# A change to a kernel

A Trainium2 kernel in raw Bass. Each change is traced through the code before it is run; then its result is given, and at the end why.

## The inputs

From the reference program:

~~~python
D_MODEL = 1024
BATCH = 1
SEQ = 512
DEPTH = 2
D_RNN = 1024
RNN_BLOCKS = 16
RNN_BLOCK = D_RNN // RNN_BLOCKS
CONV_WIDTH = 4
LRU_C = 8.0
N_HEADS = 16
QK_NOPE = 64
QK_ROPE = 32
V_HEAD = 64
Q_LORA = 384
KV_LORA = 256
ROPE_THETA = 10000.0
Q_BLOCK = 128
D_MIX = N_HEADS * V_HEAD
IN_WIDTH = 2 * D_RNN + Q_LORA + KV_LORA + QK_ROPE + 2 * D_MIX
D_FF = 3 * D_MODEL
FFN_CONV_WIDTH = 3
ALPHA = (2 * DEPTH) ** 0.25
BETA = (8 * DEPTH) ** -0.25
EPS = 1e-6
NEG_INF = -1e30
HY_WIDTH = D_MODEL // 4
HY_GROUPS = 4
ATT_WIDTH = D_MODEL // 2
ATT_HEADS = 4
ATT_HEAD_DIM = ATT_WIDTH // (2 * ATT_HEADS)
POOL_WINDOWS = (2, 4, 8, 16)
POOL_WIDTH = D_MODEL - HY_WIDTH - ATT_WIDTH
POOL_GROUP = POOL_WIDTH // len(POOL_WINDOWS)
IN_WIDTH_2 = 3 * HY_WIDTH + 3 * ATT_WIDTH + POOL_WIDTH
ROPE_THETA_2 = 500000.0
ROPE_DIM = ATT_HEAD_DIM // 4
HY_EMB = 33
HY_BANDS = (HY_EMB - 1) // 2
HY_FILTER_HIDDEN = 64
HY_DECAY_TARGET = 1e-2
HY_FAST_DECAY = 0.3
HY_SLOW_DECAY = 1.5
HY_SHIFT = 0.0
def setup_inputs(seed=0):
    out = dict(first_inputs(seed))
    for name, value in second_inputs(seed + 1).items():
        if name != "x":
            out[name + "_2"] = value
    return out
def setup_inputs(seed=0):
    import zlib
    import numpy as np
    out = dict(_drawn_inputs(seed))
    spreads = {}
    factors = {'gx_b': 8.0,
     'ga_b': 27.099,
     'q_norm_g': 8.0,
     'kv_norm_g': 8.0,
     'ffn_conv_b': 3.672,
     'hy_conv_b_2': 3.948,
     'hy_fb1_2': 6.194,
     'hy_freq1_2': 5.392,
     'hy_fb2_2': 4.656,
     'hy_freq2_2': 5.101,
     'att_lq1_2': 7.924,
     'att_lk1_2': 5.522,
     'att_lk2_2': 11.13,
     'att_subln_g_2': 3.466,
     'pool_b_2': 7.706,
     'pool_scale_2': 4.454,
     'moe_bgc_2': 7.952,
     'moe_bgf_2': 25.298,
     'ple_bg_2': 26.165,
     'att_lq2_2': 4.401}
    for name, (base, spread) in spreads.items():
        noise = np.random.default_rng([zlib.crc32(name.encode()), seed]).standard_normal(out[name].shape)
        drawn = base * np.exp(spread * noise) if base else spread * noise
        out[name] = jnp.asarray(drawn.astype(out[name].dtype))
    for name, factor in factors.items():
        out[name] = (out[name] * factor).astype(out[name].dtype)
    return out
~~~

## The kernel

This version passes the check below. Parts that the changes do not touch are left out, as marked.

~~~python
from contextlib import ExitStack
import numpy as np
import concourse.bass as bass
from concourse import mybir
F32 = mybir.dt.float32
F32R = mybir.dt.float32r
I32 = mybir.dt.int32
ALU = mybir.AluOpType
ACT = mybir.ActivationFunctionType
AXX = mybir.AxisListType.X
ds = bass.ds
P = 128
S = 512
D = 1024
DEPTH = 2
HEAD = 1
C8 = D // P
# ... lines 18 to 22 left out
FC = FF // P
SCALE1 = float((NOPE + ROPE) ** -0.5)
EPS1 = 1e-6
PAIRS = HEADS // 2
# ... lines 27 to 59 left out
    at, out = 0, {}
# ... lines 61 to 70 left out
        self.sem, self.n, self.off = sem, 0, 0
# ... lines 72 to 92 left out
    def at(self, name, kb, shape, dt=F32):
        size = int(np.prod(shape[1:])) * 4
        off = self.base + int(kb * 1024)
        assert off + size <= self.end, (name, off + size - self.end)
        return self.nc.alloc_sbuf_tensor_at(name, shape, dt, offset=off)
class Shared:
    def __init__(self, nc, mem, ps):
        self.ps = ps
        self.xh = mem.at("xh", 0, [P, C8, S], F32R)
        self.xl = mem.at("xl", 16, [P, C8, S], F32R)
        self.ring = mem.at("ring", 32, [P, RAW, 8 * P])
        self.wh = mem.at("wh", 48, [P, SPLIT, 8, P], F32R)
        self.wl = mem.at("wl", 56, [P, SPLIT, 8, P], F32R)
# ... lines 106 to 114 left out
def split_unit(g, nc, sem, sh, slot, split_slot, n, apart=None):
    g.sem_inc(sem["w_turn"], 1)
    raw = sh.ring[:, slot, :]
    hi, lo = (t.rearrange("p a b -> p (a b)") for t in apart or (sh.wh[:, split_slot, :, :], sh.wl[:, split_slot, :, :]))
    nc.gpsimd.tensor_scalar(hi, raw, 1.0, 0.0, ALU.mult, ALU.add).then_inc(sem["w_hi"], 1)
    g.wait_ge(sem["w_hi"], n + 1)
    nc.gpsimd.tensor_tensor(lo, raw, hi, ALU.subtract).then_inc(sem["w_split"], 1)
def stream_units(sp, sem, ring, d_w, first, start, stop):
    u = start
    while u < stop:
        turns = (stop - u) // RAW
        if u % RAW or not turns:
            sp.wait_ge(sem["w_split"], u + 1)
# ... lines 128 to 130 left out
        with sp.Fori(0, turns) as i:
            for j in range(RAW):
                sp.wait_ge(sem["w_split"], i * RAW + (u + j + 1))
                load_unit(sp, sem, ring, d_w, j, i * RAW + (first + u + j + RAW))
        u += turns * RAW
def split_units(g, nc, sem, sh, start, stop):
    def split(n, arrived, slot, split_slot):
        if arrived is not None:
            g.wait_ge(sem[f"w_in{slot}"], arrived)
        g.wait_ge(sem["unit_done"], n + 1)
# ... lines 141 to 160 left out
def three(nc, out, wh, wl, xh, xl, first, last, **kw):
    nc.tensor.matmul(out, wh, xh, start=first, stop=False, **kw)
    nc.tensor.matmul(out, wh, xl, start=False, stop=False, **kw)
    return nc.tensor.matmul(out, wl, xh, start=False, stop=last, **kw)
def unit_products(pe, nc, sem, sh, xh, xl, bank, n, parity, first=True, last=True, ready=None, order=range(8), apart=None):
    pe.wait_ge(sem["w_split"], n + 1)
    wh, wl = apart or (sh.wh[:, parity, :, :], sh.wl[:, parity, :, :])
    for k in order:
        if ready is not None and k in ready:
            pe.wait_ge(sem[ready[k][0]], ready[k][1])
        mm = three(nc, bank, wh[:, k, :], wl[:, k, :], xh[:, k, :], xl[:, k, :],
# ... lines 172 to 186 stand in the diff
    return at
def shifted_norm(nc, sem, sh, r, z0, x0, t0, ident, ones_c, ones_d, eps, eps_copy, gain, shift, sqb, sqa, za, tk, of_x):
    ps, z, xh, xl = sh.ps, sh.z, sh.xh, sh.xl
    ps_shift, ps_res, ps_acc, ps_sum, ps_sq = ps[:, 4, :], ps[:, 5, :], ps[:, 6, :], ps[:, 7, :], ps[:, 4, :]
# ... lines 191 to 193 left out
    class Tensor:
        def first_mean(self, pe):
            pe.wait_ge(sem["z_ready"], z0 + 1)
            nc.tensor.matmul(ps_shift, ones_c, z[:, 0, :], start=True, stop=True).then_inc(sem["shift_mm"], 1)
        def sums(self, pe, filling=lambda step: None):
# ... lines 199 to 209 left out
            pe.wait_ge(sem["z_ready"], z0 + C8)
# ... lines 211 to 221 left out
    class Vector:
        def before(self, dve, do, m):
# ... lines 224 to 229 left out
            V.scalar_tensor_tensor(z[:, m, :], xl[:, m, :], ALPHA, ps_res, ALU.mult, ALU.add).then_inc(sem["t_taken"], 1)
# ... lines 231 to 233 left out
        def add(self, dve, do, m, bank):
            V = nc.vector
            if of_x and m < 2:
                V.scalar_tensor_tensor(z[:, m, :], z[:, m, :], ALPHA, bank, ALU.mult, ALU.add).then_inc(sem["z_ready"], 1)
            else:
                V.tensor_tensor(z[:, m, :], z[:, m, :], bank, ALU.add).then_inc(sem["z_ready"], 1)
            dve.wait_ge(sem["z_ready"], z0 + m + 1)
# ... lines 241 to 246 left out
            elif m == 2:
                do(V.tensor_tensor(ps_acc, za, z[:, m, :], ALU.add))
            elif m == C8 - 2:
                V.tensor_tensor(za, z[:, m, :], ps_acc, ALU.add).then_inc(sem["za_ready"], 1)
            elif 2 < m < C8 - 2:
# ... lines 252 to 277 left out
    class Scalar:
        def residual(self, act, m):
            if m:
                act.wait_ge(sem["t_taken"], t0 + m)
            nc.scalar.activation(ps_res, xh[:, m, :], ACT.Copy, scale=ALPHA).then_inc(sem["t_ready"], 1)
        def root_there(self, act):
            nc.scalar.activation(eps_copy, eps, ACT.Sqrt).then_inc(sem["sqrt_there"], 1)
        def squares(self, act, m):
            if m < 2:
                act.wait_ge(sem["zs_ready"], 2 * r + m + 1)
            else:
                act.wait_ge(sem["z_ready"], z0 + m + 1)
                act.wait_ge(sem["sq_acc"], r * (C8 - 2) + (m - 2 if m > 2 else 1))
            nc.scalar.activation(sqb[:, m % 2, :], z[:, m, :], ACT.Square).then_inc(sem["sq_part"], 1)
        def root(self, act):
            act.wait_ge(sem["var_ready"], r + 1)
            nc.scalar.activation(std, var, ACT.Sqrt, bias=eps).then_inc(sem["std_there"], 1)
# ... lines 295 to 301 stand in the diff
            if m:
                g.wait_ge(sem["sq_part"], r * C8 + m + 1)
            if m == 1:
                nc.gpsimd.tensor_tensor(sqa, sqb[:, 0, :], sqb[:, 1, :], ALU.add).then_inc(sem["sq_acc"], 1)
# ... lines 306 to 308 left out
        def low_parts(self, g):
            for k in range(C8):
                g.wait_ge(sem["xa_ready"], x0 + k + 1)
                nc.gpsimd.tensor_tensor(xl[:, k, :], z[:, k, :], xh[:, k, :], ALU.subtract).then_inc(sem["x_ready"], 1)
    return Tensor(), Vector(), Scalar(), Pool()
def entry_sums(nc, sem, sh, r, x0, ident, ones_d, bias, shift_b, eps, sqb, sqa, tk):
    ps, z = sh.ps, sh.z
    ps_bias, ps_sums, ps_sq, ps_sq7, ps_delta = ps[:, 7, 256:256 + C8], ps[:, 1, 0:4 * C8], ps[:, 3, 0:4], ps[:, 2, 0:4], ps[:, 4, :]
    delta, square, var, std, rstd, part = (tk[:, n, :] for n in range(6))
    class Tensor:
        def mean_bias(self, pe):
            nc.tensor.matmul(ps_bias, ones_d, bias, start=True, stop=True).then_inc(sem["bias_mm"], 1)
        def sums(self, pe):
# ... lines 322 to 325 left out
            for k in range(C8):
                pe.wait_ge(sem["xa_ready"], x0 + k + 1)
# ... lines 328 to 336 left out
    class Vector:
        def shift(self, dve, do):
            V = nc.vector
            dve.wait_ge(sem["bias_mm"], 1)
            do(V.reduce_sum(part[:, 0:1], ps_bias, AXX))
            do(V.tensor_scalar(shift_b, bias, part[:, 0:1], None, ALU.subtract))
# ... lines 343 to 354 left out
    class Scalar:
        def rows(self, act, gain, zn):
            def square(k):
                act.wait_ge(sem["xa_ready"], x0 + k + 1)
# ... lines 359 to 361 left out
            for k in range(C8 + 1):
                if k < C8:
                    act.wait_ge(sem["zn_ready"], zn + k + 1)
                    nc.scalar.activation(z[:, k, :], z[:, k, :], ACT.Identity, scale=gain(k), bias=shift_b[:, k:k + 1]
                                         ).then_inc(sem["xa_ready"], 1)
# ... lines 367 to 369 left out
            nc.scalar.activation(std, var, ACT.Sqrt, bias=eps).then_inc(sem["std_there"], 1)
# ... lines 371 to 380 left out
def entry_norm(nc, sem, sh, ident, par, g0, b0, tk):
    ps, z, xh, xl = sh.ps, sh.z, sh.xh, sh.xl
# ... lines 383 to 388 left out
        V = nc.vector
# ... lines 390 to 393 left out
            V.tensor_tensor(z[:, k, :], z[:, k, :], ps_rstd, ALU.mult).then_inc(sem["in_rows"], 1)
            if k + 2 < C8:
                do(V.tensor_tensor(z[:, k + 2, :], z[:, k + 2, :], ps_delta, ALU.subtract))
    def scalar(act):
# ... lines 398 to 411 stand in the diff
def reduce_angle(dve, nc, step, r, ang, n):
    step.step(dve, nc.vector.tensor_scalar(n, ang, 1.0 / TWO_PI, MAGIC, ALU.mult, ALU.add))
    step.step(dve, nc.vector.tensor_scalar(n, n, -MAGIC, None, ALU.add))
    step.step(dve, nc.vector.scalar_tensor_tensor(r, n, -PI2_A, ang, ALU.mult, ALU.add))
# ... lines 416 to 418 left out
def first_block(nc, mem, sh, d_x, d_pos, d_cst, d_w, d_gw, d_par, d_par2):
    with ExitStack() as ctx:
        ps, xh, xl = sh.ps, sh.xh, sh.xl
        at = mem.at
# ... lines 423 to 458 left out
        sqa = at("sqa", 180, [P, S])
        za = at("za", 182, [P, S])
        ones_c = at("ones_c", 203.1875, [P, P])
# ... lines 462 to 468 stand in the diff
                 "kpe_ready", "dve_step", "ang_ready", "sin_ready", "abs_ready", "expl_ready", "lru_ready", "half_ready",
                 "gate_mm", "gate_sig", "a_ready", "th_ready", "w1_ready", "m2_ready", "mu_ready", "g_ready", "rnn_done",
                 "v_mm", "v_ready", "q_mm", "k_mm", "qn_ready", "qr_ready", "k_ready", "s_mm", "nmax_ready", "p_ready",
                 "t_mm", "pt_ready", "pn_ready", "y_mm", "y_taken", "merged", "gb_sig", "ga_sig",
                 "ff_tap", "ff_conv", "ff_gelu", "ff_done", "bias_mm"])
        sem, sem_range = sems(nc, ctx, names)
# ... lines 475 to 478 left out
        def col(layer, name, k=0):
            return one(pars[layer], k + PAR1[name][0])
# ... lines 481 to 502 left out
        norms = [shifted_norm(nc, sem, sh, 2 * layer + n, (2 * layer + n) * C8, (2 * layer + n) * C8, layer * C8, ident, ones_c[:, :],
                              ones_d[:, :], eps[:, 3:4], eps[:, 2:3],
                              lambda k, layer=layer, n=n: col(layer, f"ln{n + 1}_g", k), lambda k, layer=layer, n=n: col(layer, f"ln{n + 1}_b", k),
# ... lines 506 to 510 left out
        with nc.Block() as block:
            @block.sync
            def _(sp):
# ... lines 514 to 531 left out
                for layer in range(DEPTH):
                    at = counts(layer, PER1)
                    gates_from = U_X // 2
                    if layer:
                        stream_units(sp, sem, sh.ring, d_w, 0, layer * U1, layer * U1 + gates_from)
                        sp.wait_ge(sem["x_ready"], at("x_ready", 0))
# ... lines 538 to 550 left out
            def _(g):
# ... lines 552 to 560 left out
                g.wait_ge(sem["w_split"], 1)
                nc.gpsimd.tensor_tensor(lo, raw, hi, ALU.subtract).then_inc(sem["w_split"], 1)
# ... lines 563 to 583 left out
            def _(pe):
                pe.sem_inc(sem["unit_done"], SPLIT)
                for layer in range(DEPTH):
                    at = counts(layer, PER1)
                    def unit(bank, n, parity, xh=sh.xh, xl=sh.xl, **kw):
                        unit_products(pe, nc, sem, sh, xh, xl, bank, at("w_split", n), parity, **kw)
                    if layer:
                        two_units(pe, nc, sem, sh, xh, xl, (ps[:, 0, :], ps[:, 1, :]), layer * U1, 0, at("x_ready", -C8))
                    for u in range(2 if layer else 0, U_X):
                        if u >= 4:
                            pe.wait_ge(sem["lat_evac"], at("lat_evac", u - 3))
                        unit(ps[:, u % 4, :], u, u % 2, apart=apart_x if layer and u == 2 else None,
                             ready=None if layer or u else {k: ("first_xl", k + 1) for k in range(C8)})
# ... lines 597 to 610 left out
                    def values(c):
                        n = U_V + c
                        pe.wait_ge(sem["w_split"], at("w_split", n + 1))
                        for t in range(4):
# ... lines 615 to 619 left out
                            for k in range(KVC):
                                wh, wl = (w[:, n % 2, 4 * k:4 * k + 4, :].rearrange("p a b -> p (a b)") for w in (sh.wh, sh.wl))
                                mm = three(nc, ps[:, v_bank(t), :], lat_h[:, k, tok], lat_l[:, k, tok], wh, wl,
                                           k == 0, k == KVC - 1)
                            mm.then_inc(sem["unit_done" if t == 3 else "v_mm"], 1)
# ... lines 625 to 641 left out
                    def project_q(pp, half, bank):
# ... lines 643 to 646 left out
                        mm.then_inc(sem["unit_done" if half else "q_mm"], 1)
# ... lines 648 to 653 left out
                    def half_gate(bank, n, half):
                        if half == 0:
                            pe.wait_ge(sem["w_split"], at("w_split", n + 1))
# ... lines 657 to 659 left out
                        if half:
                            mm.then_inc(sem["unit_done"], 1)
# ... lines 662 to 685 left out
                    def weigh(p):
                        pe.wait_ge(sem["pt_ready"], at("pt_ready", 6 * p + 6))
                        for j in range(4):
                            for i in range(2):
                                h = 2 * p + i
                                mm = nc.tensor.matmul(ps[64 * i:64 * i + 64, 5, j * P:S], vals[:, j, h * VH:h * VH + VH],
                                                      pt[:, i, PT_KEYS[j]:PT_KEYS[j] + (4 - j) * P], start=(j == 0), stop=(j == 3),
                                                      skip_group_check=True)
                        mm.then_inc(sem["y_mm"], 1)
                    def project_early(p):
                        n = qk_unit(p + 1)
                        pe.wait_ge(sem["w_split"], at("w_split", n + 1))
# ... lines 698 to 711 left out
                    pe.wait_ge(sem["w_split"], at("w_split", U_QK0 + 1))
# ... lines 713 to 756 left out
                    for m in range(C8):
                        if m >= 4:
                            pe.wait_ge(sem["z_ready"], at("z_ready", m - 3))
                        unit(ps[:, m % 4, :], U_OUT + m, m % 2, merged_h, merged_l,
                             ready={C8 - 1: ("merged", at("merged", PAIRS))} if m == 0 else None)
# ... lines 762 to 769 left out
                    two_units(pe, nc, sem, sh, xh, xl, (ps[:, 0, :], ps[:, 1, :]), at("w_split", U_UP), U_UP % 2, at("x_ready", 0))
# ... lines 771 to 778 left out
                            pe.wait_ge(sem["z_ready"], at("z_ready", C8 + m - 3))
# ... lines 780 to 793 left out
            def _(act):
# ... lines 795 to 803 left out
                for layer in range(DEPTH):
# ... lines 805 to 808 left out
                        act.wait_ge(sem["unit_done"], at("unit_done", SPLIT + u + 1))
# ... lines 810 to 833 left out
                    for m in range(C8):
                        act.wait_ge(sem["unit_done"], at("unit_done", SPLIT + U_X + m + 1))
                        nc.scalar.activation(rnn_in[:, m, :], ps[:, x_bank(m), :], ACT.Identity, scale=col(layer, "conv_w", 3 * C8 + m),
                                             bias=col(layer, "conv_b", m)).then_inc(sem["x_tap"], 1)
                        if m == 0:
                            for n, (bank, width) in enumerate(((4, KVC * P), (5, QC * P))):
                                act.wait_ge(sem["lat_mm"], at("lat_mm", n + 1))
                                nc.scalar.activation(stat[:, n, :], ps[:, bank, :], ACT.Sqrt, scale=float(D) / width,
                                                     bias=eps[:, 3:4]).then_inc(sem["lat_std"], 1)
# ... lines 843 to 852 left out
                                act.wait_ge(sem["unit_done"], at("unit_done", SPLIT + U_V + c + 1))
# ... lines 854 to 861 left out
                        act.wait_ge(sem["unit_done"], at("unit_done", SPLIT + g_unit(m) + 1))
# ... lines 863 to 865 left out
                            act.wait_ge(sem["unit_done"], at("unit_done", SPLIT + qk_unit(h // 2) + 1))
# ... lines 867 to 905 left out
                        act.wait_ge(sem["unit_done"], at("unit_done", SPLIT + gate_unit(p, 0) + 1))
                        nc.scalar.activation(tb[:, :], ps[:, 6, :], ACT.Tanh, scale=0.5).then_inc(sem["gb_sig"], 1)
                        evac_pt(h + 1)
                        act.wait_ge(sem["unit_done"], at("unit_done", SPLIT + gate_unit(p, 1) + 1))
# ... lines 910 to 920 left out
                    with act.Fori(0, FC // 4) as i:
                        for j in range(4):
                            f = i * 4 + j
                            act.wait_ge(sem["ff_done"], at("ff_done", HEAD + (f - 1 if j else f)))
                            for half in range(2):
                                act.wait_ge(sem["unit_done"], at("unit_done", SPLIT + f * 2 + (U_UP + half + 1)))
                                nc.scalar.activation(taps[:, j % 2, half, :], ps[:, 2 * j + half, :], ACT.Identity,
                                                     scale=col(layer, "ffw", f + (2 * 2 * FC + half * FC)),
                                                     bias=col(layer, "ffb", f + half * FC)).then_inc(sem["ff_tap"], 1)
# ... lines 930 to 942 left out
            def _(dve):
# ... lines 944 to 947 left out
                nc.vector.tensor_tensor(sh.wl[:, 0, :, :].rearrange("p a b -> p (a b)"), sh.ring[:, 0, :],
                                        sh.wh[:, 0, :, :].rearrange("p a b -> p (a b)"), ALU.subtract).then_inc(sem["w_split"], 1)
                for k in range(C8):
                    dve.wait_ge(sem["first_xh"], k + 1)
                    nc.vector.tensor_tensor(xl[:, k, :], sh.z[:, k, :], xh[:, k, :], ALU.subtract).then_inc(sem["first_xl"], 1)
# ... lines 953 to 966 left out
                for layer in range(DEPTH):
# ... lines 968 to 1060 left out
                    def rotate_q(h, bank):
                        buf = h % 2
                        if buf:
                            dve.wait_ge(sem["unit_done"], at("unit_done", SPLIT + qk_unit(h // 2) + 1))
# ... lines 1065 to 1145 left out
                    def residual(norm, u0, per_tile, shift=None):
                        for m in range(C8):
                            if shift is not None and m == 4:
                                shift(dve, do)
                            norm.before(dve, do, m)
                            dve.wait_ge(sem["unit_done"], at("unit_done", SPLIT + u0 + (m + 1) * per_tile))
# ... lines 1152 to 1154 left out
                    with dve.Fori(0, FC // 4) as i:
                        step.enter(i, 4 * 5)
                        for j in range(4):
                            f = i * 4 + j
                            for half in range(2):
                                dve.wait_ge(sem["ff_tap"], at("ff_tap", f * 2 + half + 1))
                                for s in (1, 2):
                                    out = taps[:, j % 2, half, s:]
                                    ins = V.scalar_tensor_tensor(
                                        out, ps[:, 2 * j + half, 0:S - s], col(layer, "ffw", f + ((2 - s) * 2 * FC + half * FC)),
# ... lines 1165 to 1175 left out
                    residual(norms[2 * layer + 1][1], U_DOWN, DOWN_PER, entry[1].shift if layer == DEPTH - 1 else None)
# ... lines 1177 to 1207 left out
V_PLEG = V_OUT + C8
U2 = V_PLEG + C8
PLE_EARLY = 4
PAR2, NPAR2 = columns([("hw", 9 * HYC), ("hb", 3 * HYC), ("fb1", 1), ("fr1", 1), ("fb2", 1), ("fr2", 1),
                       ("bias", HYC), ("lq1", 1), ("lq2", 1), ("lk1", 1), ("lk2", 1), ("lam0", 1), ("lam1", 1),
                       ("sub_g", 1), ("pool_b", PC), ("pool_s", PC), ("in_g", C8), ("in_b", C8), ("ln1_g", C8),
# ... lines 1214 to 1216 left out
RT, NRT = columns([("tri", P), ("iota", P), ("base", EXPERTS), ("over", EXPERTS), ("tile", TILES), ("tok", 8),
                   ("spare", TILES - EXPERTS), ("first", 4)])
TAB, NTAB = columns([("z", S), ("win", 4 * HW), ("trig", 2 * S), ("icnt", PC * S)])
PADW = 8
# ... lines 1221 to 1227 stand in the diff
        "pool_y": PC, "poolm_mm": PC, "pool_done": PC, "vt_mm": HYC, "vt_hi": HYC, "vt_ready": HYC, "dft_mm": 3 * NG, "even_out": NF,
        "spec_evac": 2 * NF, "ys_ready": NG, "hy_done": HYC, "lam_prod": 1, "lam_mm": 1, "lam_exp": 1, "s_mm2": 4 * AHEADS,
        "nmax2": 4 * AHEADS, "p_ready2": 8 * AHEADS, "a_ready2": 4 * AHEADS, "t_mm2": 4 * AHEADS, "at_ready": 4 * AHEADS,
        "o_mm2": 4 * AHEADS, "o_sc": 4 * AHEADS, "o_sq": 4 * AHEADS, "o_std": AHEADS, "o_nrm": AHEADS, "ot_mm": AHEADS,
# ... lines 1232 to 1236 left out
        "zt_mm": 4, "zt_taken": 4, "tk_mean": 4, "tk_sq": 4, "tk_std": 4, "tk_norm": 4, "xt_mm": 8, "pg_sig": C8, "pp_done": C8, "pt_hi": 4, "pt_lo": 4,
# ... lines 1238 to 1241 left out
def second_block(nc, mem, sh, sems_before, d_cst, d_tab, d_w, first_unit, d_par, d_p, d_pw, d_rt, d_eu, d_ed, xrows, ypicks, out):
    with ExitStack() as ctx:
        ps, z, xh, xl = sh.ps, sh.z, sh.xh, sh.xl
# ... lines 1245 to 1254 left out
        stacks = [tuple(at_(f"st_{name}{h}", off, [P, S], F32R) for name, off in zip(("qa", "qb", "ka", "kb", "kl"), offs))
                  for h, offs in enumerate(((116, 118, 124, 126, 132), (120, 122, 138, 140, 134), (92, 100, 94, 102, 142), (96, 104, 116, 118, 132)))]
# ... lines 1257 to 1291 left out
        earlier = at_("earlier", 154.75, [P, 5 * EXPERTS])
# ... lines 1293 to 1338 left out
        sem, sem_range = sems(nc, ctx, names)
        def chunk(t, k):
            return t[:, k, :] if isinstance(k, int) else t[:, ds(k, 1), :]
        def col(name, k=0, n=1, rows=P):
            at_ = PAR2[name][0] + k
            return par[0:rows, at_:at_ + n]
# ... lines 1345 to 1363 left out
        LAST_FIRST = (6, 7, 0, 1, 2, 3, 4, 5)
        entry = entry_norm(nc, sem, sh, sh.cst[:, 0:P], par, PAR2["in_g"][0], PAR2["in_b"][0], tk1)
# ... lines 1366 to 1369 left out
        with nc.Block() as block:
            @block.sync
            def _(sp):
                for layer in range(DEPTH):
                    at = counts(layer, PER2)
                    if layer == 0:
                        sp.sem_inc(sem["par_in2"], 16)
                    a, w = TAB["z"]
                    sp.dma_start(emb[:, :], d_tab[:, a:a + w]).then_inc(sem["tab_in"], 16)
                    a, w = TAB["icnt"]
                    sp.dma_start(icnt[:, :, :], d_tab[:, a:a + w].rearrange("p (a n) -> p a n", a=PC)).then_inc(sem["tab_in"], 16)
# ... lines 1381 to 1392 left out
                    stream_units(sp, sem, sh.ring, d_w, first_unit, layer * U2, layer * U2 + V_OUT + 2)
                    sp.wait_ge(sem["s_mm2"], at("s_mm2", 4 * AHEADS))
                    load_ple(early_p[:, :, :], early_w[:, :, :].rearrange("p a b -> p (a b)"), 0)
                    stream_units(sp, sem, sh.ring, d_w, first_unit, layer * U2 + V_OUT + 2, layer * U2 + V_PLEG)
                    sp.wait_ge(sem["unit_done"], at("unit_done", SPLIT + V_PLEG))
# ... lines 1398 to 1404 left out
                    stream_units(sp, sem, sh.ring, d_w, first_unit, layer * U2 + V_PLEG, min(layer * U2 + U2, DEPTH * U2 - RAW))
# ... lines 1406 to 1411 left out
                    if layer + 1 < DEPTH:
                        sp.dma_start(par[:, :], d_par[layer + 1:layer + 2].rearrange("a p n -> p (a n)")).then_inc(sem["par_in2"], 16)
# ... lines 1414 to 1426 left out
                for i, k in enumerate(LAST_FIRST):
                    done = "x_ready" if i % 2 else "xa_ready"
                    sp.wait_ge(sem[done], DEPTH * PER2[done] + i // 2 + 1)
# ... lines 1430 to 1432 left out
            def _(g):
                step = Count(sem["pool_step"])
                g.sem_inc(sem["w_split"], SPLIT + 1)
# ... lines 1436 to 1438 left out
                for layer in range(DEPTH):
# ... lines 1440 to 1454 left out
                    def fold(q):
                        G = nc.gpsimd
                        for part in range(2):
                            up, down = yfull[q][:, part, 0, :], yfull[q][:, part, 1, :]
                            for parity in range(2):
                                G.tensor_tensor(folded[:, 2 * part + parity, :], up, down, ALU.subtract if part != parity else ALU.add
# ... lines 1461 to 1467 left out
                    u0 = layer * U2
# ... lines 1469 to 1485 left out
                    split_units(g, nc, sem, sh, u0 + V_PLEG + SPLIT, u0 + U2)
# ... lines 1487 to 1519 left out
                    for j in range(TILES):
                        if layer + 1 < DEPTH and j in NEXT_AT:
                            n = u0 + U2 + NEXT_AT.index(j)
# ... lines 1523 to 1530 left out
                        if j:
                            scatter_rows(j - 1)
                    scatter_rows(TILES - 1)
# ... lines 1534 to 1539 stand in the diff
                    g.wait_ge(sem[f"es_up{n}"], DEPTH * PER2[f"es_up{n}"])
                    g.wait_ge(sem[f"es_dn{n}"], DEPTH * PER2[f"es_dn{n}"])
                nc.gpsimd.dma_reset(sem_range)
            @block.tensor
            def _(pe):
                pe.sem_inc(sem["unit_done"], SPLIT)
                for layer in range(DEPTH):
                    at = counts(layer, PER2)
                    T = nc.tensor
                    def unit(bank, n, parity, rh=xh, rl=xl, **kw):
                        unit_products(pe, nc, sem, sh, rh, rl, bank, at("w_split", n), parity, **kw)
# ... lines 1551 to 1554 left out
                    two_units(pe, nc, sem, sh, xh, xl, (ps[:, 6, :], ps[:, 7, :]), at("w_split", V_POOL), 0, at("x_ready", 0),
                              **({"order": LAST_FIRST, "at_first": 2} if layer else {}))
                    def filters(t):
                        if t >= 2:
                            pe.wait_ge(sem["kf_win"], at("kf_win", t - 1))
                        T.matmul(ps[:, 6 + t % 2, :], hid[0:FH, 1, tokens(t)], col("fw3", 0, 2 * HW, FH),
                                 start=True, stop=True).then_inc(sem["filt_mm"], 1)
                    for n in range(2 * AC):
# ... lines 1563 to 1565 left out
                        if n == 0:
                            pe.wait_ge(sem["par_in2"], at("par_in2", 16))
                            pe.wait_ge(sem["tab_in"], at("tab_in", 32))
                            pe.wait_ge(sem["pool_in"], at("pool_in", PC))
                            T.matmul(ps[0:FH, 6, :], col("fw1", 0, FH, FEMB), emb[0:FEMB, :],
# ... lines 1571 to 1575 left out
                        if n == 3:
                            pe.wait_ge(sem["sine"], at("sine", 1))
                            pe.wait_ge(sem["lam_exp"], at("lam_exp", 1))
                            T.matmul(ps[0:FH, 7, :], col("fw2", 0, FH, FH), hid[0:FH, 0, :], start=True, stop=True
# ... lines 1580 to 1585 left out
                    for q in range(AC):
# ... lines 1587 to 1589 left out
                        pe.wait_ge(sem["w_split"], at("w_split", n + 1))
                        for kk in range(2):
                            k = 2 * q + kk
                            for t in range(4):
                                tok = slice(t * P, t * P + P)
                                mm = three(nc, ps[:, t, :], xh[:, k, tok], xl[:, k, tok], flat(sh.wh, n, kk), flat(sh.wl, n, kk),
                                           k == 0, k == 7, skip_group_check=True)
                        mm.then_inc(sem["unit_done"], 1)
# ... lines 1598 to 1613 left out
                    def spectra(n):
                        q, part, parity = n // 4, n // 2 % 2, n % 2
# ... lines 1616 to 1619 left out
                        if n % 4 == 0:
                            pe.wait_ge(sem["w_split"], at("w_split", u + 1))
# ... lines 1622 to 1624 left out
                        for half in range(2):
                            b_, t = 4 * part + 2 * parity + half, 2 * parity + half
                            mm = three(nc, ps[:, 6 + parity, :], sh.wh[:, u % 2, b_, :], sh.wl[:, u % 2, b_, :],
                                       rhs3_h[:, t, cols], rhs3_l[:, t, cols], half == 0, half == 1)
                        mm.then_inc(sem["unit_done" if n % 4 == 3 else "dft_mm"], 1)
                    def inverse(q):
# ... lines 1631 to 1634 left out
                        pe.wait_ge(sem["w_split"], at("w_split", n + 1))
                        for i in range(NF):
                            row = i // 2 * NF + 2 * q + i % 2
                            wh, wl = (w[:, n % 2, 2 * i:2 * i + 2, :].rearrange("p a b -> p (a b)") for w in (sh.wh, sh.wl))
# ... lines 1639 to 1642 left out
                        mm.then_inc(sem["unit_done"], 1)
# ... lines 1644 to 1719 left out
                    def out_pair(chunks, units=(0, 1)):
                        for m in units:
# ... lines 1722 to 1724 left out
                            if k == mix_order[-1]:
                                mm.then_inc(sem["unit_done"], 1)
                    pe.wait_ge(sem["att_done"], at("att_done", AHEADS - 1))
                    for m in range(2):
                        pe.wait_ge(sem["w_split"], at("w_split", V_OUT + m + 1))
# ... lines 1730 to 1737 left out
                    for m in range(2, C8):
                        if m >= 4:
                            pe.wait_ge(sem["z_ready"], at("z_ready", C8 + m - 3))
# ... lines 1741 to 1755 left out
                    two_units(pe, nc, sem, sh, xh, xl, (ps[:, 0, :], ps[:, 1, :]), at("w_split", V_PLEG), V_PLEG % 2, at("x_ready", C8))
                    pe.wait_ge(sem["router_ready"], at("router_ready", 1))
                    pe.wait_ge(sem["xa_ready"], at("xa_ready", 2 * C8))
# ... lines 1759 to 1871 left out
                    for c in range(4):
                        pe.wait_ge(sem["tk_norm"], at("tk_norm", c + 1))
                        for i, k in enumerate(LAST_FIRST):
                            mm = T.transpose(ps[:, k, c * P:c * P + P], yg[:, 2 * c, k * P:k * P + P], ident)
                            if i % 4 == 3:
                                mm.then_inc(sem["xt_mm"], 1)
            @block.scalar
            def _(act):
                for layer in range(DEPTH):
# ... lines 1881 to 1884 left out
                    act.wait_ge(sem["x_ready"], at("x_ready", C8))
# ... lines 1886 to 1889 left out
                    def hy_tile(j):
                        u = HY_ORDER[j]
                        act.wait_ge(sem["unit_done"], at("unit_done", SPLIT + hy_unit(j) + 1))
# ... lines 1893 to 1898 left out
                    for n in range(PC):
                        act.wait_ge(sem["unit_done"], at("unit_done", SPLIT + V_POOL + n + 1))
                        A(pool[:, n, PADW:PADW + S], ps[:, 6 + n, :], ACT.Copy).then_inc(sem["pool_in"], 1)
                    for n in range(2 * AC):
                        act.wait_ge(sem["unit_done"], at("unit_done", SPLIT + V_QK + n + 1))
                        A(qk[:, n, :], ps[:, n % 4, :], ACT.Copy, scale=0.125 if n < AC else 1.0).then_inc(sem["proj_evac2"], 1)
# ... lines 1905 to 1928 left out
                    act.wait_ge(sem["unit_done"], at("unit_done", SPLIT + V_V + AC))
# ... lines 1930 to 1940 left out
                    def expo(n):
# ... lines 1942 to 1944 left out
                        for c in range(2):
                            A(pexp[:, n % 2, c, :], ps[:, 2 * (n % 2) + c, :], ACT.Exp,
                              bias=small[:, n % 2, 2 + c:3 + c], accum_out=small[:, n % 2, 4 + c:5 + c]
# ... lines 1948 to 1953 left out
                    def head_out(n):
# ... lines 1955 to 1959 left out
                        A(osb[:, h % 2, b, :], ps[:, 5, 0:P], ACT.Copy, scale=r).then_inc(sem["o_sc"], 1)
# ... lines 1961 to 1966 left out
                        if n == 3:
                            act.wait_ge(sem["norm_raw"], at("norm_raw", 1))
                            A(lamt[:, 6:8], lamt[:, 6:8], ACT.Sqrt, bias=eps[:, 1:2]).then_inc(sem["norm_std"], 1)
# ... lines 1970 to 1992 left out
                    for m in range(C8):
# ... lines 1994 to 1996 left out
                        if m == 2:
                            act.wait_ge(sem["p_in"], at("p_in", 32))
                            A(early_ph[:, :, :], early_p[:, :, :], ACT.Copy, scale=0.5).then_inc(sem["pt_hi"], 1)
# ... lines 2000 to 2009 left out
                    A(pT_h[:, :, :], pT[:, :, :], ACT.Copy, scale=0.5).then_inc(sem["pt_hi"], 1)
# ... lines 2011 to 2019 left out
                    for m in range(C8):
                        act.wait_ge(sem["unit_done"], at("unit_done", SPLIT + V_PLEG + m + 1))
# ... lines 2022 to 2024 left out
                        A(to, ps[:, m % 4, :], ACT.Tanh, scale=0.5, bias=half_b[:, m:m + 1]).then_inc(sem["pg_sig"], 1)
# ... lines 2026 to 2075 left out
                    for c in range(4):
                        act.wait_ge(sem["tk_mean"], at("tk_mean", c + 1))
                        A(yg[:, 2 * c + 1, :], yg[:, 2 * c, :], ACT.Square, bias=tk[:, 1, c:c + 1], accum_out=tk[:, 2, c:c + 1]
                          ).then_inc(sem["tk_sq"], 1)
                        act.wait_ge(sem["tk_sq"], at("tk_sq", c + 1))
                        A(tk[:, 3, c:c + 1], tk[:, 2, c:c + 1], ACT.Sqrt, scale=1.0 / D, bias=eps[:, 0:1]).then_inc(sem["tk_std"], 1)
                    if layer + 1 < DEPTH:
                        act.wait_ge(sem["par_in2"], at("par_in2", 32))
                    for i, k in enumerate(LAST_FIRST):
                        if i % 4 == 0:
# ... lines 2086 to 2095 stand in the diff
                step = Count(sem["dve_step2"])
                dve.sem_inc(sem["z_ready"], C8)
                for layer in range(DEPTH):
                    at = counts(layer, PER2)
# ... lines 2100 to 2111 left out
                    dve.wait_ge(sem["par_in2"], at("par_in2", 16))
                    V.tensor_tensor(lamt[:, 0:2], col("lq1", 0, 2), col("lk1", 0, 2), ALU.mult).then_inc(sem["lam_prod"], 1)
                    def angles(n, bank):
                        dve.wait_ge(sem["f_mm"], at("f_mm", n + 1))
                        r, a, k = hid[0:FH, n, :], tmp[0:FH, 0, :], tmp[0:FH, 1, :]
                        do(V.tensor_scalar(a, ps[0:FH, bank, :], col(f"fb{n + 1}", 0, 1, FH), col(f"fr{n + 1}", 0, 1, FH),
# ... lines 2118 to 2120 left out
                    def hy_taps(j):
# ... lines 2122 to 2124 left out
                        do(V.scalar_tensor_tensor(hy[:, u, 1:], bank[:, 0:S - 1], col("hw", u), hy[:, u, 1:], ALU.mult, ALU.add))
                        V.scalar_tensor_tensor(hy[:, u, 0:S - 1], bank[:, 1:], col("hw", 6 * HYC + u), hy[:, u, 0:S - 1],
# ... lines 2127 to 2145 left out
                    dve.wait_ge(sem["tab_in"], at("tab_in", 32))
# ... lines 2147 to 2223 left out
                    def spectra_out(m):
                        q, part = m // 2, m % 2
                        if part:
                            dve.wait_ge(sem["unit_done"], at("unit_done", SPLIT + V_DFT + q + 1))
# ... lines 2228 to 2247 left out
                    def hyena_out():
                        dve.wait_ge(sem["att_done"], at("att_done", AHEADS - 1))
                        dve.wait_ge(sem["unit_done"], at("unit_done", SPLIT + V_OUT))
                        for c in range(HYC):
                            do(V.tensor_scalar(tmp[:, c, :], hy[:, 4 + c, :], col("bias", c), None, ALU.mult))
# ... lines 2253 to 2301 left out
                    for m in range(C8):
# ... lines 2303 to 2309 left out
                        dve.wait_ge(sem["unit_done"], at("unit_done", SPLIT + V_OUT + m + 1))
                        norm.add(dve, do, m, ps[:, (m + 2) % 4, :])
                    norm.normalise(dve, do)
                    V.tensor_scalar(half_b[:, :], col("ple_b", 0, C8), 0.5, None, ALU.mult).then_inc(sem["half_ready2"], 1)
# ... lines 2314 to 2364 left out
                    E = EXPERTS
# ... lines 2366 to 2385 left out
                    more, upto, shift = rsc[:, 3, 0:E], rsc[:, 3, E:2 * E], rsc[:, 3, 2 * E:3 * E]
# ... lines 2387 to 2501 left out
                    for c in range(4):
                        pick_rows(c)
                        row_sum(c)
# ... lines 2505 to 2517 stand in the diff
    with ExitStack() as ctx:
        ps = ctx.enter_context(nc.psum_tensor("ps", [P, 8, S], F32))
        mem = Memory(nc)
        sh = Shared(nc, mem, ps)
# ... lines 2522 to 2537 left out
def _first_layout(a):
    out = {}
    w1, gw, par = [], [], []
    for l in range(DEPTH):
# ... lines 2542 to 2549 left out
        order = [w_in[:, kv0:r0], tile, w_in[:, q0:kv0], w_in[:, 0:D]]
        gate_a, gate_b = _units(w_in[:, ga0:gb0]), _units(w_in[:, gb0:])
        w1.append(_units(np.concatenate(order, 1)))
# ... lines 2553 to 2558 left out
        for p in range(PAIRS):
# ... lines 2560 to 2563 left out
            for n, g in enumerate(("gx_w", "ga_w")):
# ... lines 2565 to 2598 left out
    both = np.stack([np.cos(ang), np.sin(ang)]).reshape(2, 2, P, 2, NG, P)
# ... lines 2600 to 2704 left out
~~~

## The check

Each version is built for the chip and then run in the instruction-level simulator with its race detector on. The run must end, and the outputs must be finite and agree with the reference within bounds. A version can fail by a data race, a semaphore race, a deadlock, NaN or inf, wrong values, a read of memory that it has not written, or a refusal by the build. The simulator fills memory that was never written with NaN and refuses most reads of bytes that still belong to an earlier tile.

## Change 1, to the kernel above

~~~diff
--- before.py
+++ after.py
@@ -172,15 +172,27 @@
                    first and k == order[0], last and k == order[-1])
     mm.then_inc(sem["unit_done"], 1)
 def two_units(pe, nc, sem, sh, xh, xl, banks, n, parity, ready, order=tuple(range(C8)), at_first=1):
+    def high_rows(i, k):
+        pe.wait_ge(sem["xh_ready"], ready + max(i + 1, at_first))
+        if i == 0 and at_first > 1:
+            pe.wait_ge(sem["xa_ready"], ready + at_first)
+        for j in range(2):
+            u = (parity + j) % 2
+            nc.tensor.matmul(banks[j], sh.wh[:, u, k, :], xh[:, k, :], start=i == 0, stop=False, skip_group_check=True)
+            nc.tensor.matmul(banks[j], sh.wl[:, u, k, :], xh[:, k, :], start=False, stop=False, skip_group_check=True)
+    def low_rows(i, k):
+        pe.wait_ge(sem["x_ready"], ready + i + 1)
+        for j in range(2):
+            u = (parity + j) % 2
+            mm = nc.tensor.matmul(banks[j], sh.wh[:, u, k, :], xl[:, k, :], start=False, stop=i == C8 - 1, skip_group_check=True)
+            if i == C8 - 1:
+                mm.then_inc(sem["unit_done"], 1)
     pe.wait_ge(sem["w_split"], n + 2)
     for i, k in enumerate(order):
-        pe.wait_ge(sem["x_ready"], ready + max(i + 1, at_first))
-        for j in range(2):
-            u = (parity + j) % 2
-            mm = three(nc, banks[j], sh.wh[:, u, k, :], sh.wl[:, u, k, :], xh[:, k, :], xl[:, k, :],
-                       i == 0, i == C8 - 1, skip_group_check=True)
-            if i == C8 - 1:
-                mm.then_inc(sem["unit_done"], 1)
+        high_rows(i, k)
+        if i:
+            low_rows(i - 1, order[i - 1])
+    low_rows(C8 - 1, order[-1])
 def counts(layer, per_layer):
     def at(name, value):
         return value + layer * per_layer[name]
@@ -295,7 +307,7 @@
         def normalise(self, act):
             for k in range(C8):
                 act.wait_ge(sem["zn_ready"], r * C8 + k + 1)
-                nc.scalar.activation(xh[:, k, :], z[:, k, :], ACT.Identity, scale=gain(k), bias=shift(k))
+                nc.scalar.activation(xh[:, k, :], z[:, k, :], ACT.Identity, scale=gain(k), bias=shift(k)).then_inc(sem["xh_ready"], 1)
                 nc.scalar.activation(z[:, k, :], z[:, k, :], ACT.Identity, scale=gain(k), bias=shift(k)).then_inc(sem["xa_ready"], 1)
     class Pool:
         def add_squares(self, g, m):
@@ -398,14 +410,14 @@
         for k in range(C8):
             act.wait_ge(sem["in_rows"], k + 1)
             g, b = par[:, g0 + k:g0 + k + 1], par[:, b0 + k:b0 + k + 1]
-            nc.scalar.activation(xh[:, k, :], z[:, k, :], ACT.Identity, scale=g, bias=b)
+            nc.scalar.activation(xh[:, k, :], z[:, k, :], ACT.Identity, scale=g, bias=b).then_inc(sem["xh_ready"], 1)
             nc.scalar.activation(z[:, k, :], z[:, k, :], ACT.Identity, scale=g, bias=b).then_inc(sem["xa_ready"], 1)
     def pool(g):
         for k in range(C8):
             g.wait_ge(sem["xa_ready"], k + 1)
             nc.gpsimd.tensor_tensor(xl[:, k, :], z[:, k, :], xh[:, k, :], ALU.subtract).then_inc(sem["x_ready"], 1)
     return tensor, vector, scalar, pool
-LN_SEMS = ["z_ready", "sqrt_there", "xa_ready", "x_ready"]
+LN_SEMS = ["z_ready", "sqrt_there", "xa_ready", "xh_ready", "x_ready"]
 SHIFT_SEMS = ["shift_mm", "zs_ready", "t_ready", "t_taken", "sq_part", "sq_acc", "za_ready", "sum_part", "sum_mm", "sqs_part", "sqs_mm", "delta_ready", "var_ready",
               "std_there", "rstd_there", "delta_mm", "rstd_mm", "zn_ready"]
 STREAM_SEMS = [f"w_in{j}" for j in range(RAW)] + ["w_turn", "w_hi", "w_split", "unit_done"]
@@ -462,7 +474,7 @@
         apart_x = (at("apart_xh", 80, [P, C8, P], F32R)[:, :, :], at("apart_xl", 84, [P, C8, P], F32R)[:, :, :])
         apart_up = (at("apart_uh", 192, [P, C8, P], F32R)[:, :, :], at("apart_ul", 196, [P, C8, P], F32R)[:, :, :])
         kvraw, krope, qraw = lat[:, 0:KVC, :], lat[:, KVC, :], lat[:, KVC + 1:, :]
-        names = (STREAM_SEMS + SHIFT_SEMS + ["z_ready", "x_ready", "xa_ready", "sqrt_there",
+        names = (STREAM_SEMS + SHIFT_SEMS + ["z_ready", "x_ready", "xa_ready", "xh_ready", "sqrt_there",
                  "gw_in", "par_in", "cst_in", "pos_in", "first_in0", "first_in1", "first_in2", "first_in3", "first_hi0", "first_hi1",
                  "first_xh", "first_xl", "consts", "x_in0", "x_in1", "x_in2", "x_in3",
                  "lat_evac", "x_tap", "conv_ready", "lat_sq", "lat_add", "lat_mm", "lat_std", "lat_rstd", "lat_ready",
@@ -1221,7 +1233,7 @@
 HALVES = list(range(8, 16)) + list(range(8)) + list(range(16, 32))
 def turns_of(n, k, of):
     return len(range(k, n, of))
-PER2 = {"w_split": U2, "unit_done": U2, "z_ready": C8, "x_ready": 2 * C8, "xa_ready": 2 * C8, "par_in2": 16, "tab_in": 32,
+PER2 = {"w_split": U2, "unit_done": U2, "z_ready": C8, "x_ready": 2 * C8, "xa_ready": 2 * C8, "xh_ready": 2 * C8, "par_in2": 16, "tab_in": 32,
         "trig_in": 32, "p_in": 64, "pq_mm": C8, "pq_evac": PLE_EARLY, "rt_in": 16, "proj_evac2": 2 * AC, "cos_done": 2 * AC, "ot_taken": AHEADS, "hy_tap": 3 * HYC, "hy_ready": 3 * HYC, "hy_v": HYC,
         "f_mm": 2, "angle": 2, "sine": 2, "filt_mm": 4, "kf_win": 4, "kf_done": 2, "sqk": 1,
         "norm_mm": 1, "norm_raw": 1, "norm_std": 1, "qk_ready": 2 * AC, "st_hi": AHEADS, "st_lo": AHEADS, "v_ready2": 4, "pool_in": PC, "pool_zero": 1,
@@ -1534,6 +1546,10 @@
                     if layer + 1 < DEPTH:
                         g.wait_ge(sem["dn_mm"], at("dn_mm", TILES))
                         split_apart(g, nc, sem, sh, u0 + U2 + SPLIT, apart)
+                        for i, k in enumerate(LAST_FIRST):
+                            g.wait_ge(sem["xa_ready"], at("xa_ready", 2 * C8 + i // 2 * 2 + 2))
+                            g.wait_ge(sem["xh_ready"], at("xh_ready", 2 * C8 + i + 1))
+                            nc.gpsimd.tensor_tensor(xl[:, k, :], z[:, k, :], xh[:, k, :], ALU.subtract).then_inc(sem["x_ready"], 1)
                 for n in range(2):
                     g.wait_ge(sem[f"xg_in{n}"], DEPTH * PER2[f"xg_in{n}"])
                     g.wait_ge(sem[f"y_out{n}"], DEPTH * PER2[f"y_out{n}"])
@@ -2086,10 +2102,11 @@
                             act.wait_ge(sem["xt_mm"], at("xt_mm", 7 + i // 4))
                         if layer + 1 < DEPTH:
                             g_, b_ = col("in_g", k), col("in_b", k)
-                            A(xh[:, k, :], ps[:, k, :], ACT.Identity, scale=g_, bias=b_)
-                        else:
+                            if i % 2:
+                                act.wait_ge(sem["xa_ready"], at("xa_ready", 2 * C8 + i))
+                            A(xh[:, k, :], ps[:, k, :], ACT.Identity, scale=g_, bias=b_).then_inc(sem["xh_ready"], 1)
+                        elif i % 2 == 0:
                             g_, b_ = con("out_g", k, 1), con("out_b", k, 1)
-                        if layer + 1 < DEPTH or i % 2 == 0:
                             A(z[:, k, :], ps[:, k, :], ACT.Identity, scale=g_, bias=b_).then_inc(sem["xa_ready"], 1)
             @block.vector
             def _(dve):
@@ -2505,13 +2522,18 @@
                         if c:
                             row_norm(c - 1)
                     row_norm(3)
+                    if layer + 1 < DEPTH:
+                        dve.wait_ge(sem["par_in2"], at("par_in2", 32))
                     for i, k in enumerate(LAST_FIRST):
+                        if i % 4 == (0 if layer + 1 < DEPTH else 1):
+                            dve.wait_ge(sem["xt_mm"], at("xt_mm", 7 + i // 4))
                         if layer + 1 < DEPTH:
-                            dve.wait_ge(sem["xa_ready"], at("xa_ready", 2 * C8 + i + 1))
-                            V.tensor_tensor(xl[:, k, :], z[:, k, :], xh[:, k, :], ALU.subtract).then_inc(sem["x_ready"], 1)
+                            k = LAST_FIRST[i ^ 1]
+                            if i % 2:
+                                dve.wait_ge(sem["xh_ready"], at("xh_ready", 2 * C8 + i))
+                            V.tensor_scalar(z[:, k, :], ps[:, k, :], col("in_g", k), col("in_b", k), ALU.mult, ALU.add
+                                            ).then_inc(sem["xa_ready"], 1)
                         elif i % 2:
-                            if i % 4 == 1:
-                                dve.wait_ge(sem["xt_mm"], at("xt_mm", 7 + i // 4))
                             V.tensor_scalar(z[:, k, :], ps[:, k, :], con("out_g", k, 1), con("out_b", k, 1), ALU.mult, ALU.add
                                             ).then_inc(sem["x_ready"], 1)
 def build(nc, d, out):
~~~

### Trace

1. Hunks in order.
   - `two_units` splits into `high_rows` (wh·xh, wl·xh) and `low_rows` (wh·xl), one row behind. It waits on `xh_ready`, `xa_ready` and `x_ready`.
   - `normalise` and `entry_norm` now increment `xh_ready` on the xh write.
   - `LN_SEMS`, the first block's `names` and `PER2` gain `xh_ready`.
   - Pool gains the layer-end loop that writes `xl`.
   - ACT at the layer end writes only `xh` when another layer follows.
   - DVE at that point writes `z` from PSUM, with waits on `par_in2`, `xt_mm` and `xh_ready`.

2. `two_units`, accumulation. Each bank gets `start=i == 0` on the wh·xh product of the first row. It gets `stop=i == C8 - 1` on the wh·xl product of the last. Sequence: high(0), high(1), low(0), high(2), low(1), ..., high(7), low(6), low(7). That is 24 matmuls per bank, and every (k, product) pair appears once. Only the first has start, and the two banks are distinct, so neither start clears the other's bits. `unit_done` rises by 1 per bank at low(7). Matmuls complete in program order, so the wh and wl reads are finished by then. The count of 2 is unchanged.

3. First-block counts. Norm r has x0 = r·8, and norms 0 to 2 each emit 8 `xh_ready`, 8 `xa_ready` and 8 `x_ready`. After layer 0's norm 0, ready = 0. In layer 1, `at("x_ready", -C8)` belongs to norm 1. PER1 is left out, but x0 = (2·layer+n)·C8 fixes the spacing at 16, so ready = 8. High row i waits 8+i+1, which norm 1's xh[i] meets. The initial xh uses `first_xh` and does not touch `xh_ready`. The semaphore counts agree.

4. Does the earlier start let PE overwrite a bank still being read? The old first wait was `x_ready` 1, the new one `xh_ready` 1. Both follow ACT's first normalise step, which waits `zn_ready` or `in_rows` 1 from DVE. Only ACT's z write and Pool's subtraction are dropped from the wait. They read z and xh in SBUF, while PE writes PSUM, and Pool has no PSUM operand. The residual readers of banks 0 and 1 lie ahead of the DVE statistics. In `entry_norm`, DVE goes on reading `ps_rstd` and `ps_delta` after row 0. The wait knows the same DVE progress as before, so that overlap does not grow.

5. Second-block counts for layer 0: 8 from entry, 8 from ln1, then 8 at the layer end, so values 17..24 for each of xh, xa and x. `PER2` has 16 for all three, so layer 1's `two_units` has ready = 16. Layer 1's normalise continues at 25. At the end of layer 1, xa (ACT) and x (DVE) go on from 32, as SP's `DEPTH * PER2[done] + i // 2 + 1` expects.

6. Layer end, ACT against DVE, with LAST_FIRST = 6,7,0,1,2,3,4,5.
   - i=0: ACT reads bank 6 (xh 17). DVE takes `LAST_FIRST[1]` and reads bank 7 (xa 17).
   - i=1: ACT waits `xa_ready` 17 and reads bank 7 (xh 18). DVE waits `xh_ready` 17 and reads bank 6 (xa 18).
   - i=2: ACT reads bank 0, DVE bank 1, both without a swap wait.
   - i=3: ACT waits xa 19, meaning DVE finished bank 1. DVE waits xh 19, meaning ACT finished bank 0.
   - i=7: ACT waits xa 23 and reads bank 5. DVE waits xh 23 and reads bank 4.

   If one engine lags in the earlier pair, the other is at most on a bank of the next pair. No bank has two readers at once, and the waits form no cycle.

7. PE transposes against these reads. Each c gives two `xt_mm`, so 7 means banks 6,7,0,1 are complete and 8 means all are. ACT and DVE both wait 7 at i=0 and 8 at i=4, from `i % 4 == (0 if ...)`. In the last layer DVE keeps i=1 and 5, and its `elif i % 2` still covers the odd rows. ACT's z write sits under `elif i % 2 == 0`, so all eight rows are covered.

8. Layer 1's first matmul overwrites bank 6, then 7. It waits xh ≥ 18 (`at_first` = 2) and, at i == 0, `xa_ready` ≥ 18. Those are ACT's reads of 6 and 7 and DVE's reads of 7 and 6. Without the xa wait DVE's read of bank 6 would be open; the line `pe.wait_ge(sem["xa_ready"], ready + at_first)` closes it. Units on other banks come after low(7), which waits x 24 and so every read.

9. Pool loop. i=0, k=6: xa 18 (z[7] and z[6] written), xh 17, then xl[6], x 17. i=1, k=7: xa 18, xh 18. i=4, k=2: xa 22, xh 21. i=7: xa 24, xh 24. The swapped z order is absorbed by `i // 2 * 2 + 2`. PE's `low_rows(i)` waits 16+i+1 and reads the matching k. Old readers of xl precede the xa chain through PE, ACT and DVE.

10. Could Pool be stuck before this loop? It first waits `dn_mm` and runs `split_apart`, as before; that body is left out. The loop stands before the next layer's splits, whose `unit_done` waits may need layer 1's products. Units 0 and 1 were split at `NEXT_AT`, so `w_split` n+2 is met. The last `scatter_rows` is issued earlier, so nothing visible that DVE's row norms need lies behind the loop.

11. Operands. DVE `tensor_scalar` has one PSUM input, two fp32 [P,1] pointer scalars and an SBUF output, which is legal. `par` is the reloaded one: `par_in2` 32 is waited on both engines. The z of DVE and the xh of ACT may round differently, but xl = z − xh takes up the difference.

12. Does DVE lose an ordering by no longer waiting for ACT's last xa? ACT's remaining access is a read of bank 5 and a write of xh[5]. DVE's own z writes are next read by Pool's subtraction, behind `xa_ready`, and the residual lies behind `unit_done`, hence behind x 24 and xa 24. DVE's later reads of Pool's xl lie behind the same chain.

13. The second block's name list is left out; `LN_SEMS` carries the new name and presumably feeds it. The total semaphore count cannot be formed. The riskiest access is layer 1's first write to banks 6 and 7 against the crossed ACT and DVE reads, closed by the xh 18 and xa 18 waits. No fault was found, so the forecast is a pass.

Verdict before the run: it passes the check (chance of passing: 86 in 100).

### Result

The version passed the check. It also gave the right result on a Trainium2 chip.

## Why change 1 passed

A near version failed with a data race:

~~~text
PsumBankConflict: PSUM bank conflict (core 0): Activation READ(ps) and the earlier DVE READ(ps) both use PSUM bank 6, partitions 0-31, and nothing orders them: the earlier instruction is DVE instruction #1976 and engine Activation is only synchronized with DVE instructions through #1975.
[cut]
~~~

From that version to this one:

~~~diff
--- before.py
+++ after.py
@@ -1548,5 +1548,5 @@
                         split_apart(g, nc, sem, sh, u0 + U2 + SPLIT, apart)
                         for i, k in enumerate(LAST_FIRST):
-                            g.wait_ge(sem["xa_ready"], at("xa_ready", 2 * C8 + i + 1))
+                            g.wait_ge(sem["xa_ready"], at("xa_ready", 2 * C8 + i // 2 * 2 + 2))
                             g.wait_ge(sem["xh_ready"], at("xh_ready", 2 * C8 + i + 1))
                             nc.gpsimd.tensor_tensor(xl[:, k, :], z[:, k, :], xh[:, k, :], ALU.subtract).then_inc(sem["x_ready"], 1)
@@ -2103,4 +2103,6 @@
                         if layer + 1 < DEPTH:
                             g_, b_ = col("in_g", k), col("in_b", k)
+                            if i % 2:
+                                act.wait_ge(sem["xa_ready"], at("xa_ready", 2 * C8 + i))
                             A(xh[:, k, :], ps[:, k, :], ACT.Identity, scale=g_, bias=b_).then_inc(sem["xh_ready"], 1)
                         elif i % 2 == 0:
@@ -2527,4 +2529,7 @@
                             dve.wait_ge(sem["xt_mm"], at("xt_mm", 7 + i // 4))
                         if layer + 1 < DEPTH:
+                            k = LAST_FIRST[i ^ 1]
+                            if i % 2:
+                                dve.wait_ge(sem["xh_ready"], at("xh_ready", 2 * C8 + i))
                             V.tensor_scalar(z[:, k, :], ps[:, k, :], col("in_g", k), col("in_b", k), ALU.mult, ALU.add
                                             ).then_inc(sem["xa_ready"], 1)
~~~

At the end of a layer that has a successor, ACT and DVE now both read the same PSUM banks: ACT for `xh[:, k, :]`, DVE for `z[:, k, :]`. The PSUM page, like the message, counts two reads of one bank and quadrant as a collision.

The near version let both engines walk `LAST_FIRST` in the same order. Each waited only for `par_in2` and `xt_mm`, and neither for the other, so both could start on bank 6. The message names that pair: an Activation read and DVE instruction #1976 on bank 6, unordered.

This version crosses them with `k = LAST_FIRST[i ^ 1]`. At i=0 ACT reads bank 6 and DVE bank 7. At i=1 ACT waits for `xa_ready` 17 before bank 7, and DVE waits for `xh_ready` 17 before bank 6. The same swap holds for 0/1, 2/3 and 4/5.

Crossing makes z[7] arrive before z[6]. Pool's wait `i // 2 * 2 + 2` therefore asks for both rows of a pair: 18 at i=0. The near version's `i + 1` gives 17 there, which in the crossed order would not cover z[6] (not run).

The next write to bank 6, in layer 1's `two_units`, is held by `xh_ready` 18 and, through `if i == 0 and at_first > 1`, by `xa_ready` 18.

The trace in hindsight. The forecast was right. Step 6 decided it: it ran the crossed walk and closed the bank pairs with the 17, 19 and 23 waits (the 2/3 pair, which it did not write out, has 21), which come from the lines the near version lacks. Step 9 recounted Pool's waits correctly (18/17, 22/21), and step 8 closed PE's overwrite of banks 6 and 7. 

Step 3 inferred the `xh_ready` spacing with PER1 left out, step 10 rested on the unseen body of `split_apart`, and step 13 presumed that `LN_SEMS` feeds the second block's names. The pass settles these for the build and the simulator; the separate chip result shows the right output there.

To carry over. When a change gives a second engine its own read of a PSUM bank and quadrant that another engine already reads, check that a semaphore orders the two reads bank by bank. If the order of the writes is swapped to achieve this, recount every consumer's wait against the new order.
